# A change to a kernel

A Trainium2 kernel in Tile. Each change is traced through the code before it is run; then its result is given, and at the end why.

## The inputs

From the reference program:

~~~python
D_MODEL = 1024
BATCH = 1
SEQ = 256
DEPTH = 2
N_MIXERS = 2
HEAD_DIM = 64
A_Q_HEADS = D_MODEL // HEAD_DIM
A_KV_HEADS = A_Q_HEADS // 4
A_GROUP = A_Q_HEADS // A_KV_HEADS
WINDOW = 128
B_HEADS = D_MODEL // HEAD_DIM
BLOCK = 128
REL_BUCKETS = 32
REL_MAX_DIST = 128
D_FF = 2816
EPS = 1e-6
FORGET_BIAS_INIT = 2.0
N_A_LAYERS = (DEPTH + 1) // 2
N_B_LAYERS = DEPTH // 2
A_IN = (A_Q_HEADS + 2 * A_KV_HEADS) * HEAD_DIM
B_IN = 3 * B_HEADS * HEAD_DIM + B_HEADS
kernel_name = 'hybrid_swa_sink_fox_macaron_adaln'
_drawn_inputs = setup_inputs
def setup_inputs(seed: int = 0) -> dict:
    key = jax.random.key(seed)
    ks = jax.random.split(key, 20)
    D = D_MODEL
    def nrm(k, shape, s):
        return jax.random.normal(k, shape, jnp.float32) * s
    return {
        'x': nrm(ks[0], (BATCH, SEQ, D), 1.0),
        'c': nrm(ks[1], (BATCH, D), 1.0),
        'ada_w': nrm(ks[2], (DEPTH, D, 9 * D), 0.5 * D ** -0.5),
        'ada_b': nrm(ks[3], (DEPTH, 9 * D), 0.02),
        'norm_g': 1.0 + nrm(ks[4], (DEPTH, 3, D), 0.02),
        'ffn_w13': nrm(ks[5], (DEPTH, 2, D, 2 * D_FF), D ** -0.5),
        'ffn_w2': nrm(ks[6], (DEPTH, 2, D_FF, D), D_FF ** -0.5),
        'rel_bias': nrm(ks[7], (REL_BUCKETS, A_Q_HEADS), 0.5),
        'swa_w_in': nrm(ks[8], (N_A_LAYERS, D, A_IN), D ** -0.5),
        'swa_w_out': nrm(ks[9], (N_A_LAYERS, A_Q_HEADS * HEAD_DIM, D), (A_Q_HEADS * HEAD_DIM) ** -0.5),
        'swa_q_g': 1.0 + nrm(ks[10], (N_A_LAYERS, HEAD_DIM), 0.02),
        'swa_k_g': 1.0 + nrm(ks[11], (N_A_LAYERS, HEAD_DIM), 0.02),
        'swa_sink': nrm(ks[12], (N_A_LAYERS, A_Q_HEADS), 0.5),
        'fox_w_in': nrm(ks[13], (N_B_LAYERS, D, B_IN), D ** -0.5),
        'fox_w_out': nrm(ks[14], (N_B_LAYERS, B_HEADS * HEAD_DIM, D), (B_HEADS * HEAD_DIM) ** -0.5),
        'fox_b_f': FORGET_BIAS_INIT + nrm(ks[15], (N_B_LAYERS, B_HEADS), 0.1),
        'fox_q_g': 1.0 + nrm(ks[16], (N_B_LAYERS, HEAD_DIM), 0.02),
        'fox_k_g': 1.0 + nrm(ks[17], (N_B_LAYERS, HEAD_DIM), 0.02),
    }
def setup_inputs(seed=0):
    import zlib
    import numpy as np
    out = dict(_drawn_inputs(seed))
    spreads = {}
    factors = {'norm_g': 7.525,
     'swa_q_g': 8.0,
     'swa_k_g': 8.0,
     'swa_sink': 32.004,
     'fox_b_f': 39.192,
     'fox_q_g': 8.0,
     'fox_k_g': 8.0}
    for name, (base, spread) in spreads.items():
        noise = np.random.default_rng([zlib.crc32(name.encode()), seed]).standard_normal(out[name].shape)
        drawn = base * np.exp(spread * noise) if base else spread * noise
        out[name] = __import__('jax').numpy.asarray(drawn.astype(out[name].dtype))
    for name, factor in factors.items():
        out[name] = (out[name] * factor).astype(out[name].dtype)
    return out
~~~

## The kernel

This version passes the check below. Parts that the changes do not touch are left out, as marked.

~~~python
import bisect
import heapq
import math
import numpy as np
import concourse.bass as bass
import concourse.tile as tile
from concourse import bass_isa, mybir
F32 = mybir.dt.float32
F32R = mybir.dt.float32r
AF = mybir.ActivationFunctionType
ALU = mybir.AluOpType
PSUM = bass.MemoryType.PSUM
DRAM = bass.MemoryType.DRAM
P = 128
W = 1024
D = 1024
KT = D // P
S = 256
DFF = 2816
CH = 256
NST = 4
NCH = DFF // CH
HD = 64
NH = 16
BIG = 1.0e30
EPS = 1e-6
TAIL = 4
PACE = [(0.2, 0.95)] + [(0.0, 0.95)] * 5
WINDOW = 40e3
HOLD = 600.0
DMARG = 1368.476
BOTH = 1
AHEAD = (3, 3)
LAG = (3, 2)
NZ = (4, 2, 4, 2)
HOOK = (0, 0)
ALT = 800.0
TC = {}
# ... lines 39 to 64 left out
class Base:
    def __init__(self, pool, shape, dtype, tag, bufs, name):
        self.pool, self.shape, self.dtype, self.tag, self.bufs, self.name = pool, shape, dtype, tag, bufs, name
        self.tile, self.left, self.done, self.key, self.held = None, 0, 0.0, None, False
        self.writer, self.readers = {}, {}
        free = math.prod(shape[1:])
        self.grain = 1 if free <= 64 else 32
    def real(self):
        if self.tile is None:
            kw = {} if self.bufs is None else {"bufs": self.bufs}
            self.tile = self.pool.tile(self.shape, self.dtype, tag=self.tag, name=self.name, **kw)
        return self.tile
class View:
    def __init__(self, base, p, cols, steps):
        self.base, self.p, self.cols, self.steps = base, p, cols, steps
    @property
    def shape(self):
        return (self.p[1] - self.p[0], *self.cols.shape)
    def real(self):
        r = self.base.real()
        for f in self.steps:
            r = f(r)
        return r
    def _with(self, f, p=None, cols=None):
        return View(self.base, p or self.p, self.cols if cols is None else cols, self.steps + [f])
    def __getitem__(self, key):
        k = key if isinstance(key, tuple) else (key,)
        p = self.p
        if k[0] != slice(None):
            p = (self.p[0] + (k[0].start or 0), self.p[0] + k[0].stop)
        return self._with(lambda r: r[key], p, self.cols[k[1:]])
    def rearrange(self, pattern, **sizes):
        return self._with(lambda r: r.rearrange(pattern, **sizes), None, _rearranged(self.cols, pattern, sizes))
    def bitcast(self, dt):
        return self._with(lambda r: r.bitcast(dt))
    def unsqueeze(self, d):
        return self._with(lambda r: r.unsqueeze(d), None, np.expand_dims(self.cols, d - 1))
    def to_broadcast(self, shape):
        return self._with(lambda r: r.to_broadcast(shape), None, np.broadcast_to(self.cols, shape[1:]))
    def custom(self, f):
        return self._with(f)
    def cells(self):
        g = self.base.grain
        cc = {int(c) // g for c in np.unique(self.cols)}
        halves = [h for h in range(2) if self.p[0] < 64 * h + 64 and self.p[1] > 64 * h]
        return [(h, c) for h in halves for c in cc]
class Pool:
    def __init__(self, rec, real, bufs, psum=False):
        self.rec, self.real, self.bufs, self.psum = rec, real, bufs, psum
    def tile(self, shape, dtype, tag=None, name=None, bufs=None):
        b = Base(self.real, shape, dtype, tag or name, bufs, name)
        b.key = (id(self), b.tag)
        b.psum = self.psum
        self.rec.slots[b.key] = bufs or self.bufs
        self.rec.bases.append(b)
        cols = np.arange(math.prod(shape[1:])).reshape(shape[1:])
        return View(b, (0, shape[0]), cols, [])
# ... lines 122 to 125 left out
    def __init__(self, rec, name, real):
        self.rec, self.name, self.real = rec, name, real
    def __getattr__(self, method):
        return lambda *a, **k: self.rec.add(self.name, self.real, method, a, k)
class Recorder:
    def __init__(self):
        self.ops, self.bases, self.slots, self.pe, self.releases = [], [], {}, 0.0, []
        self.bg, self.urgent, self.paced, self.marks = False, None, None, []
    def add(self, eng, real, method, a, k):
# ... lines 135 to 140 left out
        o.start = None
        o.eng, o.deps, o.succ, o.n, o.bg, o.urgent, o.bytes = eng, {}, [], len(self.ops), self.bg, self.urgent, 0
        o.dur = self.cost(eng, method, out, ins, k, o)
        o.alts, o.port = {eng: (o.dur, o.emit)}, self.shares_port(eng, method, out, a, k)
# ... lines 145 to 147 left out
        o.bases = list({id(v.base): v.base for v in outs + ins}.values())
        dep = lambda q: q is not None and q is not o and o.deps.__setitem__(q.n, q)
        for v in ins:
            b = v.base
            for c in v.cells():
                dep(b.writer.get(c))
                b.readers.setdefault(c, {})[eng] = o
            if b.psum and eng != "PE":
                dep(b.writer.get("pe"))
                b.readers.setdefault("pe", {})[eng] = o
        for v in outs:
            b = v.base
            for c in v.cells():
                dep(b.writer.get(c))
                for q in b.readers.pop(c, {}).values():
                    dep(q)
                b.writer[c] = o
            if b.psum and eng == "PE":
                dep(b.writer.get("pe"))
                for q in b.readers.pop("pe", {}).values():
                    dep(q)
                b.writer["pe"] = o
# ... lines 170 to 176 left out
    def call(real, method, a, k):
        un = lambda v: v.real() if isinstance(v, View) else v
        return lambda: getattr(real, method)(*[un(v) for v in a], **{n: un(v) for n, v in k.items()})
    def also(self, o, engine, method, *a, **k):
        ins = [v for v in (*a[0 if "out" in k else 1:], *(v for n, v in k.items() if n not in ("out", "accum_out")))
               if isinstance(v, View)]
        dur = self.cost(engine.name, method, k.get("out", a[0] if a else None), ins, k, o)
        o.alts[engine.name] = dur, self.call(engine.real, method, a, k)
    @staticmethod
    def shares_port(eng, method, out, a, k):
        if eng == "POOL":
            return method not in ("memset", "dma_start")
        if eng != "DVE":
            return False
        n = sum(isinstance(v, View) and not v.base.psum for v in (k.get("in0"), k.get("in1")))
        return n == 2 or method in ("tensor_scalar", "tensor_copy") and not any(
            isinstance(v, View) and v.base.psum for v in (out, *a, k.get("in0")))
    @staticmethod
    def cost(eng, method, out, ins, k, o):
        n = out.cols.size if isinstance(out, View) else 1
        psum = any(v.base.psum for v in ins)
        if method == "dma_start":
            d = out if isinstance(out, View) else ins[0]
# ... lines 200 to 209 left out
        if eng == "ACT":
            return 0.8333 * n + (51 if psum else 94) + 93 * scalars
        if eng == "POOL":
            if k.get("op") == ALU.pow:
# ... lines 214 to 219 left out
        if method in ("tensor_tensor_reduce", "scalar_tensor_tensor"):
            scalars -= "accum_out" in k
        fast = method in ("tensor_scalar", "tensor_copy") and not psum
        return (0.52 if fast else 1.0417) * n + 68 + 60 * scalars
    def run(self, window=None):
        LAT = {("PE", "PE"): 0, ("ACT", "ACT"): 60, ("DVE", "DVE"): 127, ("POOL", "DVE"): 60, ("POOL", "ACT"): 75,
               ("POOL", "POOL"): 20, ("ACT", "PE"): 262, ("DVE", "PE"): 230, ("DVE", "ACT"): 128,
               ("ACT", "DVE"): 131, ("DVE", "POOL"): 155, ("ACT", "POOL"): 159}
        lat = lambda q, o: 975 if q.bytes else LAT.get((q.eng, o.eng), 198 if "PE" in (q.eng, o.eng) else 140)
        window = window or WINDOW
        ops = self.ops
        end = self.pe
# ... lines 232 to 260 left out
        def fits(o):
            need = {}
            for b in o.bases:
                if not b.held:
                    need[b.key] = need.get(b.key, 0) + 1
                    ahead = 0
                    for z in order[b.key]:
                        if z is b or ahead >= free[b.key]:
                            break
                        ahead += not z.held
# ... lines 271 to 282 left out
        for o in ops:
            o.wait, o.ready = len(o.deps), 0.0
            if not o.wait:
                heapq.heappush(pending, (0.0, o.n))
        def finish(o, t, end):
# ... lines 288 to 299 left out
            for s in o.succ:
                s.wait -= 1
                s.ready = max(s.ready, o.end + lat(o, s))
                if not s.wait:
                    heapq.heappush(pending, (s.ready, s.n))
                    heapq.heappush(events, s.ready)
        while len(done) < len(ops):
            if not events:
                raise RuntimeError("no instruction can be issued")
            t = heapq.heappop(events)
            while events and events[0] <= t:
                heapq.heappop(events)
            while pending and pending[0][0] <= t:
                o = ops[heapq.heappop(pending)[1]]
                for e in o.alts:
                    bisect.insort(avail[e], (o.due, o.n))
            while self.releases and self.releases[0][0] <= t:
                free[heapq.heappop(self.releases)[1]] += 1
            for e in engines:
                while busy[e] <= t:
                    pick = None
                    off = max(0.0, t - pes[low].at)
                    soon = [ops[n] for r, n in pending if r < t + 2600 and ops[n].eng == e] if HOLD and e != "PE" else ()
                    for i, (due, n) in enumerate(avail[e][:60]):
                        o = ops[n]
                        if e == "PE" and o.at > pes[low].at + window:
                            break
                        if o.bytes and e == "SP" and len(flight) >= 8 and flight[-8] > t:
                            break
                        if o.port and port["DVE" if e == "POOL" else "POOL"] > t:
                            continue
                        if fits(o):
                            if e != o.eng:
                                dur = o.alts[e][0]
                                back = busy[o.eng] - t
                                for d2, n2 in avail[o.eng]:
                                    if n2 == n or back > 1e4:
                                        break
                                    back += ops[n2].dur
                                if t + dur > t + max(back, 0) + o.dur + ALT:
                                    continue
                            if any(p.ready < t + o.dur and p.due < o.due and p.due + off + HOLD < t + o.dur
                                   for p in soon):
                                break
                            pick = i
                            break
                    if pick is None:
                        break
                    o = ops[avail[e].pop(pick)[1]]
                    if len(o.alts) > 1:
                        for z in o.alts:
                            if z != e:
# ... lines 352 to 354 left out
                    busy[e] = t + o.dur
                    if o.port and e in port:
                        port[e] = busy[e]
                    if e == "PE":
                        while t >= tick + 3413.3:
                            cold = active < 1400
                            active = 0.0
# ... lines 362 to 373 left out
                    heapq.heappush(events, busy[e])
                    while low < len(pes) - 1 and pes[low].start is not None:
                        low += 1
                    finish(o, t, o.end)
# ... lines 378 to 381 left out
def build(tc, nc, ap, out):
    from contextlib import ExitStack
    with ExitStack() as ctx:
        rec = Recorder()
        _build(ctx, rec, tc, nc, ap, out)
        with tc.manual_schedule():
            rec.run()
def _build(ctx, rec, tc, nc, ap, out):
    def pool(name, bufs, **kw):
        return Pool(rec, ctx.enter_context(tc.tile_pool(name=name, bufs=bufs, **kw)), bufs, kw.get("space") == PSUM)
    cp = pool("cp", 1)
    wp = pool("wp", 39)
    bp = pool("bp", 10)
    sp = pool("sp", 8)
    tp = pool("tp", 4)
    mp = pool("mp", 1)
    ps = pool("ps", 8, space=PSUM)
    dr = pool("dr", 1, space=DRAM)
    V, A, G = Engine(rec, "DVE", nc.vector), Engine(rec, "ACT", nc.scalar), Engine(rec, "POOL", nc.gpsimd)
    T, Q = Engine(rec, "PE", nc.tensor), Engine(rec, "SP", nc.sync)
    def psum():
        return ps.tile([P, 512], F32, tag="ps", name="ps")
    def pacc():
        return ps.tile([P, 512], F32, tag="ps", name="pa")
    gate = mp.tile([P, D], F32, name="gate")
# ... lines 407 to 410 left out
    x = [cp.tile([P, D], F32, name=f"x{h}") for h in range(2)]
# ... lines 412 to 414 left out
    colb = cp.tile([P, 2, 9, KT], F32, name="colb")
    A.dma_start(colb, ap["colb"])
    colb1 = cp.tile([P, 2, 3, KT], F32, name="colb1")
    gcol = cp.tile([P, 6, KT], F32, name="gcol")
    A.dma_start(gcol, ap["gcol"])
    ident = cp.tile([P, P], F32, name="ident")
# ... lines 421 to 423 left out
    mhalf = cp.tile([P, 8], F32, name="mhalf")
    G.memset(mhalf, -0.5)
    ones = cp.tile([P, P], F32, name="ones")
    G.memset(ones, 1.0)
    rec.urgent = -60e3
    A.activation(crow, crow, AF.Silu)
    cb = cp.tile([P, D], F32, name="cb")
    for i in range(2):
        pc = psum()
        T.matmul(pc, ones[0:1, :], crow[:, i * 512 : i * 512 + 512], start=True, stop=True)
        A.copy(cb[:, i * 512 : i * 512 + 512], pc)
    rec.urgent = None
    V.tensor_scalar(out=colb1, in0=colb.rearrange("p l (s m) k -> p l s m k", m=3).custom(lambda r: r[:, :, :, 1, :]),
                    scalar1=1.0, scalar2=None, op0=ALU.add)
    qkg = cp.tile([P, 2, 2], F32, name="qkg")
    sink = cp.tile([P, NH], F32, name="sink")
    msink = cp.tile([P, NH], F32, name="msink")
    bfb = cp.tile([P, NH], F32, name="bfb")
    def small_inputs():
        G.dma_start(qkg, ap["qkg"])
        V.tensor_scalar(out=qkg[:, :, 0], in0=qkg[:, :, 0], scalar1=HD ** -0.5, scalar2=None, op0=ALU.mult)
        G.dma_start(sink, ap["sink"].to_broadcast([P, NH]))
        V.tensor_scalar(out=msink, in0=sink, scalar1=-1.0, scalar2=None, op0=ALU.mult)
        G.dma_start(bfb, ap["bf"].to_broadcast([P, NH]))
    def load(src):
        t = wp.tile([P, W], F32, tag="w", name="wraw")
        t = t[:, : src.shape[-1]]
        Q.dma_start(t, src)
        return t
    def split(raw):
        n = raw.shape[-1]
        hi = wp.tile([P, W], F32R, tag="w", name="whi")[:, :n]
        lo = wp.tile([P, W], F32R, tag="w", name="wlo")[:, :n]
        A.copy(hi, raw)
        V.tensor_tensor(out=lo, in0=raw, in1=hi.bitcast(F32), op=ALU.subtract)
        return hi, lo
    plan = []
    def piece(name, *idx):
        a = ap[name]
        for t in idx:
            a = a[t]
        plan.extend((name, a[t]) for t in range(a.shape[0]))
    def plan_ffn(l, f):
        for c in range(NCH):
            if l + f > 0:
                piece("w13b", 2 * l + f - 1, c)
            elif c >= NST:
                piece("w13a", c - NST)
            piece("w2", l, f, c)
# ... lines 473 to 484 left out
    def weights(name, n):
        pieces = plan[used[0] : used[0] + n]
        used[0] += n
        assert all(p[0] in name for p in pieces)
        return [split(load(p[1])) for p in pieces]
    def mm3(o, st, mv, start, stop):
        sh, sl = st
        mh, ml = mv
        T.matmul(o, sh, mh, start=start, stop=False)
        T.matmul(o, sh, ml, start=False, stop=False)
        T.matmul(o, sl, mh, start=False, stop=stop)
    def dot(raw, acc):
        V.scalar_tensor_tensor(out=raw, in0=raw, scalar=1.0, in1=cb, op0=ALU.mult, op1=ALU.mult, accum_out=acc)
    def new_mod():
        return [tp.tile([P, KT], F32, tag=f"mod{i}", name=f"mod{i}", bufs=2) for i in range(3)]
    def mod_finish(l, m, t, k=slice(0, KT)):
        if m % 3 != 1:
            V.tensor_tensor(out=t[:, k], in0=t[:, k], in1=colb[:, l, m, k], op=ALU.add)
        elif k.stop - k.start == 1:
            V.scalar_tensor_tensor(out=t[:, k], in0=t[:, k], scalar=colb1[:, l, m // 3, k],
                                   in1=gcol[:, 3 * l + m // 3, k], op0=ALU.add, op1=ALU.mult)
        else:
            V.tensor_tensor(out=t[:, k], in0=t[:, k], in1=colb1[:, l, m // 3, k], op=ALU.add)
            V.tensor_tensor(out=t[:, k], in0=t[:, k], in1=gcol[:, 3 * l + m // 3, k], op=ALU.mult)
    def ada(l, m, t):
        for k in range(KT):
            dot(load(ap["ada"][l, m, k]), t[:, k : k + 1])
            yield
        mod_finish(l, m, t)
        if m % 3 == 2:
            sc = dr.tile([KT, P], F32, name=f"gsc{l}{m}")
            pt = psum()
            T.transpose(pt[:KT, 0:P], t, ident)
            g = tp.tile([KT, P], F32, tag="grow", name="grow", bufs=1)
            A.copy(g, pt[:KT, 0:P])
            Q.dma_start(sc, g)
            row = sc.custom(lambda r: bass.AP(tensor=r.tensor, offset=r.offset, ap=[[0, P], [1, D]]))
            Q.dma_start(gate, row)
    def new_hT():
        return [[wp.tile([P, 4, S], F32R, tag="w", name=f"hT{i}{j}") for j in range(2)] for i in range(2)]
    def hTk(hT, k, tok):
        return hT[0][k // 4][:, k % 4, tok], hT[1][k // 4][:, k % 4, tok]
    def residual(h, accs, gs, dhs, n):
        for dh in dhs:
            for a in range(0, 512, n):
                c = slice(dh * 512 + a, dh * 512 + a + n)
                t = bp.tile([P, 512], F32, tag="b", name="t")[:, :n]
                V.scalar_tensor_tensor(out=t, in0=gate[:, c], scalar=gs, in1=accs[dh][:, a : a + n],
                                       op0=ALU.mult, op1=ALU.mult)
                V.tensor_tensor(out=x[h][:, c], in0=x[h][:, c], in1=t, op=ALU.add)
                yield c
    def rstd(h):
        ss = tp.tile([P, 2], F32, tag="ss", name="ss")
        for dh in range(2):
            c = slice(dh * 512, dh * 512 + 512)
            t = bp.tile([P, 512], F32, tag="b", name="t")
            A.activation(t, x[h][:, c], AF.Square, scale=1.0 / 32.0, accum_out=ss[:, dh : dh + 1])
        u = tp.tile([P, 1], F32, tag="u", name="u")
        V.tensor_scalar(out=u, in0=ss[:, 0:1], scalar1=ss[:, 1:2], scalar2=EPS, op0=ALU.add, op1=ALU.add)
        rs = tp.tile([P, 1], F32, tag="rs", name="rs")
        G.tensor_tensor(out=rs, in0=u, in1=mhalf[:, 0:1], op=ALU.pow)
        return rs
    def norm(h, eng=None):
        rs = rstd(h)
        xn = []
        for dh in range(2):
            c = slice(dh * 512, dh * 512 + 512)
            t = bp.tile([P, 512], F32, tag="b", name="xn")
            if eng is A:
                A.activation(t, x[h][:, c], AF.Copy, scale=rs)
            else:
                V.tensor_scalar(out=t, in0=x[h][:, c], scalar1=rs, scalar2=None, op0=ALU.mult)
            xn.append(t)
        return xn
    def norm_T(h, xn, mod, hT):
        for dh in range(2):
            pt = psum()
            t = bp.tile([P, 512], F32, tag="b", name="hnat")
            for j in range(4):
                T.transpose(pt[:, j * P : j * P + P], xn[dh][:, j * P : j * P + P], ident)
            for j in range(4):
                k = 4 * dh + j
                jj = slice(j * P, j * P + P)
                if dh:
                    V.tensor_scalar(out=t[:, jj], in0=pt[:, jj], scalar1=mod[1][:, k : k + 1],
                                    scalar2=mod[0][:, k : k + 1], op0=ALU.mult, op1=ALU.add)
                else:
                    A.activation(t[:, jj], pt[:, jj], AF.Identity, scale=mod[1][:, k : k + 1],
                                 bias=mod[0][:, k : k + 1])
            tv = t.rearrange("p (a b) -> p a b", a=4)
            hi = hT[0][dh][:, :, h * P : h * P + P]
            lo = hT[1][dh][:, :, h * P : h * P + P]
            A.copy(hi, tv)
            V.tensor_tensor(out=lo, in0=tv, in1=hi.bitcast(F32), op=ALU.subtract)
    def start(hT):
        xn = [norm(0), norm(1, A)]
        xT = []
        for g in range(2):
            t = wp.tile([P, 4, S], F32, tag="w", name="xT")
            for h in range(2):
                pt = psum()
                for j in range(4):
                    T.transpose(pt[:, j * P : j * P + P], xn[h][g][:, j * P : j * P + P], ident)
                A.copy(t[:, :, h * P : h * P + P], pt.rearrange("p (a b) -> p a b", a=4))
            xT.append(t)
        banks = [[pool_() for _ in range(2)] for pool_ in (pacc, pacc, psum, psum)]
        mod = new_mod()
        def modulated(k):
            for m in range(2):
                dot(load(ap["ada"][0, m, k]), mod[m][:, k : k + 1])
                mod_finish(0, m, mod[m], slice(k, k + 1))
            t = sp.tile([P, S], F32, tag="s", name="h0")
            o = V.tensor_scalar(out=t, in0=xT[k // 4][:, k % 4, :], scalar1=mod[1][:, k : k + 1],
                                scalar2=mod[0][:, k : k + 1], op0=ALU.mult, op1=ALU.add)
            rec.also(o, A, "activation", t, xT[k // 4][:, k % 4, :], AF.Identity, scale=mod[1][:, k : k + 1],
                     bias=mod[0][:, k : k + 1])
            hi, lo = hTk(hT, k, slice(0, S))
            A.copy(hi, t)
            V.tensor_tensor(out=lo, in0=t, in1=hi.bitcast(F32), op=ALU.subtract)
        modulated(0)
        for k in range(KT):
            w = [split(load(ap["w13s"][k, i])) for i in range(NST // 2)]
            if k + 1 < KT:
                modulated(k + 1)
            for c in range(NST):
                a = (c % 2) * 512
                for h in range(2):
                    mm3(banks[c][h], hTk(hT, k, slice(h * P, h * P + P)),
                        (w[c // 2][0][:, a : a + 512], w[c // 2][1][:, a : a + 512]), k == 0, k == KT - 1)
        return banks
    def ffn(l, f, hT, pre, nT, hook, last, nb=2, tail=TAIL):
        w13 = lambda c: weights("w13a" if l + f == 0 else "w13b", 4)
        def gated(pt):
            g = sp.tile([P, 256], F32, tag="s", name="sil")
            A.activation(g, pt[:, 0:256], AF.Silu)
            V.tensor_tensor(out=g, in0=g, in1=pt[:, 256:512], op=ALU.mult)
            return g
        def finish_b(g, h, gT):
            tok = slice(h * P, h * P + P)
            pt2 = psum()
            for ft in range(2):
                T.transpose(pt2[:, ft * P : ft * P + P], g[:, ft * P : ft * P + P], ident)
            pv = pt2[:, 0:256].rearrange("p (a b) -> p a b", a=2)
            A.copy(gT[:, 0, :, tok], pv)
            V.tensor_tensor(out=gT[:, 1, :, tok], in0=pv, in1=gT[:, 0, :, tok].bitcast(F32), op=ALU.subtract)
        def chunk_b(w, h):
            pt = psum()
            tok = slice(h * P, h * P + P)
            for k in range(KT):
                hi, lo = w[k // 2]
                cc = slice((k % 2) * 512, (k % 2) * 512 + 512)
                mm3(pt, hTk(hT, k, tok), (hi[:, cc], lo[:, cc]), k == 0, k == KT - 1)
            return pt
        def chunk_a(w, gT, ft):
            pt = psum()
            for gu in range(2):
                for k in range(KT):
                    hi, lo = w[k // 2]
                    a = (k % 2) * 512 + gu * 256 + ft * P
                    mm3(pt[:, gu * 256 : gu * 256 + 256], (hi[:, a : a + P], lo[:, a : a + P]),
                        hTk(hT, k, slice(0, S)), k == 0, k == KT - 1)
            g = sp.tile([P, 256], F32, tag="s", name="sil")
            A.activation(g, pt[:, 0:256], AF.Silu)
            V.tensor_tensor(out=g, in0=g, in1=pt[:, 256:512], op=ALU.mult)
            A.copy(gT[:, 0, ft, :], g)
            V.tensor_tensor(out=gT[:, 1, ft, :], in0=g, in1=gT[:, 0, ft, :].bitcast(F32), op=ALU.subtract)
        accs = []
        def down(c, w, gT, halves, dhs=(0, 1)):
            if not accs:
                accs.extend([pacc() for _ in range(2)] for _ in range(2))
            for h in halves:
                tok = slice(h * P, h * P + P)
                for ft in range(2):
                    for dh in dhs:
                        cc = slice(dh * 512, dh * 512 + 512)
                        mm3(accs[h][dh], (gT[:, 0, ft, tok], gT[:, 1, ft, tok]), (w[ft][0][:, cc], w[ft][1][:, cc]),
                            c == 0 and ft == 0, c == NCH - 1 and ft == 1)
        pend, late = [], []
        gTs = lambda: wp.tile([P, 2, 2, S], F32R, tag="w", name="gT")
        first = len(pre)
        if pre:
            for c in range(first):
                gT = gTs()
                rec.bg = True
                for h in range(2):
                    late.append((gated(pre[c][h]), h, gT))
                rec.bg = False
                pend.append([c, None, gT])
        else:
            first = nb
            wb = []
            for c in range(nb):
                wb.append(weights("w13b", 4))
                pend.append([c, weights("w2", 2), gTs()])
            pts = [[chunk_b(wb[c], 0)] for c in range(nb - 1)]
            nT[1]()
            pts.append([chunk_b(wb[nb - 1], 0)])
            for c in range(nb):
                finish_b(gated(pts[c][0]), 0, pend[c][2])
                pts[c].append(chunk_b(wb[c], 1))
            late = [(gated(pts[c][1]), 1, pend[c][2]) for c in range(nb)]
        for c in range(first, NCH):
            if c > first or not pre:
                w = w13(c)
            else:
                for q in pend:
                    q[1] = weights("w2", 2)
                w = w13(c)
            gT = gTs()
            if l + f == 0 and c == 6:
                small_inputs()
                swa_table()
            for ft in range(2):
                chunk_a(w, gT, ft)
                while late and (ft == 1 or len(late) > 2):
                    finish_b(*late.pop(0))
            pend.append([c, weights("w2", 2), gT])
            keep = max(1, tail - (NCH - 1 - c))
            while len(pend) > keep:
                down(*pend.pop(0), (0, 1))
        for h in range(2):
            for dhs in ((0,), (1,)) if last and h == 1 else ((0, 1),):
                for i, q in enumerate(pend):
                    if h == 1 and i == HOOK[0] and not last:
                        hook()
                    down(*q, (h,), dhs)
                yield h, accs[h], dhs
    PTs, vts = [], []
    def zeroed(nv, npt):
        vts.clear()
        PTs.clear()
        for n in range(max(nv, npt)):
            for tiles, m, na, c in ((vts, nv, 4, slice(HD, 2 * HD)), (PTs, npt, 2, slice(0, P))):
                if n < m:
                    t = wp.tile([P, W], F32R, tag="w", name="zeroed")
                    G.memset(t.bitcast(F32).rearrange("p (a c) -> p a c", a=na)[:, :, c], 0.0)
                    tiles.append(t)
    def qk_norm(pj, nqk):
        sq = bp.tile([P, 512], F32, tag="b", name="sq")
        A.activation(sq[:, : nqk * HD], pj[:, : nqk * HD], AF.Square, scale=1.0 / 8.0)
        ss = tp.tile([P, 8], F32, tag="qss", name="qss")
        V.tensor_reduce(out=ss[:, :nqk], in_=sq[:, : nqk * HD].rearrange("p (a b) -> p a b", b=HD),
                        axis=mybir.AxisListType.X, op=ALU.add)
        V.tensor_scalar(out=ss[:, :nqk], in0=ss[:, :nqk], scalar1=EPS, scalar2=None, op0=ALU.add)
        rs = tp.tile([P, 8], F32, tag="qrs", name="qrs")
        G.tensor_tensor(out=rs[:, :nqk], in0=ss[:, :nqk], in1=mhalf[:, :nqk], op=ALU.pow)
        return rs
    def vt_of(g):
        return vts[g % len(vts)].rearrange("p (i t c) -> p i t c", i=2, t=2)[:, :, :, 0:192]
    def evac_v(src, vt, h):
        def o(i):
            return vt[:, i, h, :].rearrange("p (a c) -> p a c", a=3).custom(lambda r: r[:, 0:3:2, :])
        hi, lo = o(0), o(1)
        A.copy(hi, src)
        V.tensor_tensor(out=lo, in0=src, in1=hi.bitcast(F32), op=ALU.subtract)
    def evac_qk(pt, g, o):
        A.activation(o[:, 0, :], pt, AF.Copy, scale=g)
        V.scalar_tensor_tensor(out=o[:, 1, :], in0=pt, scalar=g, in1=o[:, 0, :].bitcast(F32),
                               op0=ALU.mult, op1=ALU.subtract)
        return o
    def project(w, hT, ncol, h):
        pj = psum()
        tok = slice(h * P, h * P + P)
        for k in range(KT):
            hi, lo = w[k // 2]
            cc = slice((k % 2) * ncol, (k % 2) * ncol + ncol)
            mm3(pj[:, :ncol], hTk(hT, k, tok), (hi[:, cc], lo[:, cc]), k == 0, k == KT - 1)
        return pj
    def scores(head, e, qT, kT, m0, m1, sinks):
        pS = psum()
        r = slice(e * HD, e * HD + HD)
        for h in range(2):
            tok = slice(h * P, h * P + P)
            mm3(pS[:, h * 256 : h * 256 + 256], (qT[r, 0, tok], qT[r, 1, tok]), (kT[r, 0, :], kT[r, 1, :]), True, True)
        t = bp.tile([P, 512], F32, tag="b", name="t")
        nm = tp.tile([P, 2], F32, tag="nm", name="nm")
        den = tp.tile([P, 2], F32, tag="den", name="den")
        init = msink[:, head : head + 1] if sinks else 3.0e38
        segs = ((0, 128, m0), (128, 384, m1))
        for h, (a, b, m) in enumerate(segs):
            V.tensor_tensor_reduce(out=t[:, a:b], in0=pS[:, h * 256 : h * 256 + b - a], in1=m, scale=-1.0,
                                   scalar=init, op0=ALU.add, op1=ALU.min, accum_out=nm[:, h : h + 1])
        for h, (a, b, m) in enumerate(segs):
            A.activation(t[:, a:b], t[:, a:b], AF.Exp, scale=-1.0, bias=nm[:, h : h + 1],
                         accum_out=den[:, h : h + 1])
        if sinks:
            es = tp.tile([P, 2], F32, tag="es", name="es")
            A.activation(es, nm, AF.Exp, bias=sink[:, head : head + 1])
            V.tensor_tensor(out=den, in0=den, in1=es, op=ALU.add)
        V.reciprocal(den, den)
        for h, (a, b, m) in enumerate(segs):
            V.tensor_scalar(out=t[:, a:b], in0=t[:, a:b], scalar1=den[:, h : h + 1], scalar2=None, op0=ALU.mult)
        return t
    def values(head, e, t, vt, po, OT):
        pT = pacc()
        for j, a in enumerate((256, 0, 128)):
            T.transpose(pT[:, j * P : j * P + P], t[:, a : a + P], ident)
        PT = PTs[head % len(PTs)].rearrange("p (a b) -> p a b", a=2)
        A.copy(PT[:, 0, 128:512], pT[:, 0:384])
        V.tensor_tensor(out=PT[:, 1, 128:512], in0=pT[:, 0:384], in1=PT[:, 0, 128:512].bitcast(F32), op=ALU.subtract)
        for kt in range(2):
            mv = slice(256, 512) if kt == 0 else slice(0, 256)
            vc = slice(e * HD, e * HD + P)
            mm3(po[:, 0:256], (vt[:, 0, kt, vc], vt[:, 1, kt, vc]), (PT[:, 0, mv], PT[:, 1, mv]),
                e == 0 and kt == 0, e == 1 and kt == 1)
        if e == 1:
            hp = head // 2
            if hp % 4 == 0:
                for i in range(2):
                    OT[i].append(wp.tile([P, 4, S], F32R, tag="w", name=f"OT{i}"))
            hi, lo = OT[0][hp // 4][:, hp % 4, :], OT[1][hp // 4][:, hp % 4, :]
            A.copy(hi, po[:, 0:256])
            V.tensor_tensor(out=lo, in0=po[:, 0:256], in1=hi.bitcast(F32), op=ALU.subtract)
    def attend(project_group, ngroups, maps, OT, sinks, ahead, middle):
        first = [project_group(g) for g in range(BOTH)]
        for it in first:
            next(it)
        middle()
        ready = [next(it) for it in first]
        for g in range(BOTH, ahead):
            ready.append(list(project_group(g))[1])
        lag, po, head = [], [None], 0
        def run(item):
            if item[1] == 0:
                po[0] = pacc()
            values(item[0], item[1], item[2], item[3], po[0], OT)
        for g in range(ngroups):
            for qT, kT, vt in ready[g]:
                for e in range(2):
                    m0, m1 = maps(head)
                    t = scores(head, e, qT, kT, m0, m1, sinks)
                    lag.append((head, e, t, vt))
                    if len(lag) > LAG[not sinks]:
                        run(lag.pop(0))
                    head += 1
            if g + ahead < ngroups:
                ready.append(list(project_group(g + ahead))[1])
        for it in lag:
            run(it)
    def wout(src, OT, hook):
        ws = weights(src, 8)
        accs = [[pacc() for _ in range(2)] for _ in range(2)]
        for h in range(2):
            tok = slice(h * P, h * P + P)
            for hp in range(8):
                if h == 1 and hp == HOOK[1]:
                    hook()
                hi, lo = ws[hp]
                for dh in range(2):
                    cc = slice(dh * 512, dh * 512 + 512)
                    mm3(accs[h][dh], (OT[0][hp // 4][:, hp % 4, tok], OT[1][hp // 4][:, hp % 4, tok]), (hi[:, cc], lo[:, cc]), hp == 0, hp == 7)
            yield h, accs[h], (0, 1)
    def new_OT():
        return [[], []]
    relsc = []
    def swa_table():
        oh = bp.tile([32, 384], F32, tag="b", name="oh")
        Q.dma_start(oh, ap["onehot"])
        rb = tp.tile([32, NH], F32, tag="rb", name="rb", bufs=1)
        Q.dma_start(rb, ap["rel"])
        neg = bp.tile([NH, 384], F32, tag="b", name="neg")
        Q.dma_start(neg, ap["negmask"])
        pt = psum()
        T.matmul(pt[:NH, :384], rb, oh, start=True, stop=True)
        r = bp.tile([NH, 384], F32, tag="b", name="r")
        V.tensor_tensor(out=r, in0=pt[:NH, :384], in1=neg, op=ALU.add)
        sc = dr.tile([32, NH * 384], F32, name="relsc")
        Q.dma_start(sc.custom(lambda r: r.rearrange("b (h u) -> h b u", h=NH)), r.unsqueeze(1).to_broadcast([NH, 32, 384]))
        relsc.append(sc)
    def swa_maps():
        sc = relsc[0]
        M = []
        for g in range(4):
            m = wp.tile([P, 4, 256], F32, tag="w", name="relM")
            for a in range(4):
                src = sc.custom(lambda r, g=g, a=a: bass.AP(
                    tensor=r.tensor, offset=r.offset + g * 4 * 384 + 127 - 32 * a,
                    ap=[[NH * 384 - 1, 32], [384, 4], [1, 256]]))
                Q.dma_start(m[32 * a : 32 * a + 32], src)
            M.append(m)
        return M
    def swa(hT, nT):
        OT = new_OT()
        M = []
        def group(g):
# ... lines 870 to 874 left out
            a, b = (wp.tile([P, W], F32R, tag="w", name="qkv") for _ in range(2))
            part = lambda t, c: t[:, c : c + 512].rearrange("p (i s) -> p i s", i=2)
            vt = vt_of(g)
            for h in range(2):
                if h == 1:
                    yield
                pj = project(w, hT, 384, h)
                rs = qk_norm(pj, 5)
                qn = sp.tile([P, 256], F32, tag="s", name="qn")
                V.tensor_tensor(out=qn.rearrange("p (a b) -> p a b", b=HD),
                                in0=pj[:, 0:256].rearrange("p (a b) -> p a b", b=HD),
                                in1=rs[:, 0:4].unsqueeze(2).to_broadcast([P, 4, HD]), op=ALU.mult)
                kn = sp.tile([P, 256], F32, tag="s", name="kn")
                V.tensor_scalar(out=kn[:, 0:128].rearrange("p (a b) -> p a b", b=HD),
                                in0=pj[:, 256:320].unsqueeze(1).to_broadcast([P, 2, HD]),
                                scalar1=rs[:, 4:5], scalar2=None, op0=ALU.mult)
                evac_v(pj[:, 320:384].unsqueeze(1).to_broadcast([P, 2, HD]), vt, h)
                for p2 in range(2):
# ... lines 893 to 899 left out
    def fox_maps(fl):
        b16 = bfb.unsqueeze(1).to_broadcast([P, 2, NH])
        t16 = lambda n: tp.tile([P, 2, NH], F32, tag=n, name=n, bufs=1)
        z, e, u, r, lf = t16("fz"), t16("fe"), t16("fu"), t16("fr"), t16("lf")
        V.tensor_tensor(out=z, in0=fl, in1=b16, op=ALU.add)
        V.tensor_scalar(out=r, in0=z, scalar1=-1.0, scalar2=None, op0=ALU.mult)
        V.tensor_tensor(out=e, in0=z, in1=r, op=ALU.min)
        A.activation(e, e, AF.Exp)
        V.tensor_scalar(out=u, in0=e, scalar1=1.0, scalar2=None, op0=ALU.add)
        A.activation(lf, u, AF.Ln)
        V.scalar_tensor_tensor(out=r, in0=u, scalar=-1.0, in1=e, op0=ALU.add, op1=ALU.subtract)
        V.reciprocal(u, u)
        V.tensor_tensor(out=r, in0=r, in1=u, op=ALU.mult)
        V.tensor_tensor(out=lf, in0=lf, in1=r, op=ALU.subtract)
        V.scalar_tensor_tensor(out=lf, in0=z, scalar=0.0, in1=lf, op0=ALU.min, op1=ALU.subtract)
        tri = bp.tile([P, 256], F32, tag="b", name="tri")
        Q.dma_start(tri, ap["tri"])
        pt = psum()
        T.matmul(pt[:, 0:16], tri[:, 0:128], lf[:, 0, :], start=True, stop=True)
        T.matmul(pt[:, 16:32], tri[:, 128:256], lf[:, 0, :], start=True, stop=False)
        T.matmul(pt[:, 16:32], tri[:, 0:128], lf[:, 1, :], start=False, stop=True)
        F = t16("F")
        V.tensor_copy(F, pt[:, 0:32].rearrange("p (a b) -> p a b", a=2))
        pt2 = psum()
        T.matmul(pt2[:NH, 0:256], lf[:, 0, :], tri, start=True, stop=True)
        pt3 = psum()
        T.matmul(pt3[:NH, 0:128], lf[:, 1, :], tri[:, 0:128], start=True, stop=True)
        nF = bp.tile([NH, 256], F32, tag="b", name="nF")
        nF1 = bp.tile([NH, 128], F32, tag="b", name="nF1")
        V.tensor_scalar(out=nF, in0=pt2[:NH, 0:256], scalar1=-1.0, scalar2=None, op0=ALU.mult)
        V.tensor_scalar(out=nF1, in0=pt3[:NH, 0:128], scalar1=-1.0, scalar2=None, op0=ALU.mult)
        V.tensor_tensor(out=nF[:, 128:256], in0=nF[:, 128:256], in1=nF1, op=ALU.add)
        sc = dr.tile([NH, 256], F32, name="foxsc")
        Q.dma_start(sc, nF)
        M0, M1 = [], []
        for g in range(4):
            if g % 2 == 0:
                m0 = wp.tile([P, 8, P], F32, tag="w", name="M0")
                M0.append(m0)
            m = wp.tile([P, 4, 256], F32, tag="w", name="M1")
            src = sc.custom(lambda r, g=g: bass.AP(tensor=r.tensor, offset=r.offset + g * 1024,
                                                   ap=[[0, P], [256, 4], [1, 256]]))
            Q.dma_start(m, src)
            hs = slice(g * 4, g * 4 + 4)
            mg = m0[:, (g % 2) * 4 : (g % 2) * 4 + 4, :]
            G.tensor_tensor(out=mg, in0=m[:, :, 0:128],
# ... lines 946 to 952 left out
    def fox(hT, nT):
        OT = new_OT()
        fl = tp.tile([P, 2, NH], F32, tag="fl", name="fl", bufs=1)
        M = []
        def group(j):
# ... lines 958 to 962 left out
            a = wp.tile([P, W], F32R, tag="w", name="qk")
            part = lambda c: a[:, c : c + 512].rearrange("p (i s) -> p i s", i=2)
            vt = vt_of(j)
            for h in range(2):
                if h == 1:
                    yield
                pj = project(w, hT, n, h)
                if j == 0:
                    V.tensor_copy(fl[:, h, :], pj[:, 384:400])
                rs = qk_norm(pj, 4)
                qn = sp.tile([P, 256], F32, tag="s", name="qn")
                V.tensor_tensor(out=qn.rearrange("p (a b) -> p a b", b=HD),
                                in0=pj[:, 0:256].rearrange("p (a b) -> p a b", b=HD),
                                in1=rs[:, 0:4].unsqueeze(2).to_broadcast([P, 4, HD]), op=ALU.mult)
                evac_v(pj[:, 256:384].rearrange("p (a b) -> p a b", b=HD), vt, h)
                for p2 in range(2):
# ... lines 979 to 986 left out
    def mods(i):
        l, s = subs[i]
        jobs = [(l, 3 * s + 2)]
        if i + 1 < len(subs):
            l2, s2 = subs[i + 1]
            jobs += [(l2, 3 * s2 + 1), (l2, 3 * s2)]
# ... lines 993 to 996 left out
        for l2, m in jobs:
            for _ in ada(l2, m, mod[m % 3]):
                n += 1
                rec.paced = i, n / (8 * len(jobs))
        rec.paced = None
        return mod
    hT = new_hT()
    pre, nT = start(hT), ()
    for i, (l, s) in enumerate(subs):
        last = i == len(subs) - 1
        mod = mods(i)
        xn, hN = [], None if last else new_hT()
        nN = [lambda h=h, hN=hN, xn=xn, mod=mod: norm_T(h, xn[h], mod, hN) for h in range(2)]
        hook = (lambda: None) if last else nN[0]
        if s == 1:
            gen = wout("fwout" if l else "swout", (fox if l else swa)(hT, nT), hook)
        else:
            gen = ffn(l, s // 2, hT, pre, nT, hook, last)
            pre = ()
        for h, accs, dhs in gen:
            for c in residual(h, accs, 1.0 if s == 1 else 0.5, dhs, 256 if len(dhs) == 1 else 512):
                if last:
                    Q.dma_start(out[h][:, c], x[h][:, c])
            if not last:
                xn.append(norm(h))
        hT, nT = hN, nN
def _layout(inputs):
    import numpy as np
# ... lines 1025 to 1027 left out
    a["c"] = f["c"]
    a["ada"] = f["ada_w"].transpose(0, 2, 1).reshape(2, 9, KT, P, D)
    a["colb"] = f["ada_b"].reshape(2, 9, KT, P).transpose(3, 0, 1, 2)
    a["gcol"] = f["norm_g"].reshape(6, KT, P).transpose(2, 0, 1)
    w13 = (f["ffn_w13"].reshape(4, 4, 2, P, 2, NCH, CH).transpose(0, 5, 1, 3, 2, 4, 6).reshape(4, NCH, 4, P, W))
    a["w13a"], a["w13b"] = w13[0, NST:], w13[1:]
    ws = f["ffn_w13"][0, 0].reshape(KT, P, 2, NCH, CH).transpose(0, 3, 1, 2, 4)[:, :NST]
    a["w13s"] = ws.reshape(KT, NST // 2, 2, P, 2 * CH).transpose(0, 1, 3, 2, 4).reshape(KT, NST // 2, P, W)
    a["w2"] = f["ffn_w2"].reshape(2, 2, NCH, 2, P, D)
    a["rel"] = f["rel_bias"]
# ... lines 1038 to 1067 left out
def kernel(**inputs):
    import concourse.bacc as bacc
    from concourse.bass_utils import run_bass_kernel_spmd
    arrays = _layout(inputs)
    nc = bacc.Bacc("TRN2", target_bir_lowering=False, num_devices=1)
    aps = {n: nc.dram_tensor(f"in_{n}", a.shape, mybir.dt.from_np(a.dtype), kind="ExternalInput").ap()
           for n, a in arrays.items()}
    out = nc.dram_tensor("out_y", (2, P, D), F32, kind="ExternalOutput").ap()
    with tile.TileContext(nc, **TC) as tc:
        build(tc, nc, aps, out)
    r = run_bass_kernel_spmd(nc, [{f"in_{n}": a for n, a in arrays.items()}], core_ids=[0])
    return r.results[0]["out_y"].reshape(1, S, D)
~~~

## The check

Each version is built for the chip and then run in the instruction-level simulator with its race detector on. The run must end, and the outputs must be finite and agree with the reference within bounds. A version can fail by a data race, a semaphore race, a deadlock, NaN or inf, wrong values, a read of memory that it has not written, or a refusal by the build. The simulator fills memory that was never written with NaN and refuses most reads of bytes that still belong to an earlier tile. Tile gives a tile its slot at its first write; tiles of one tag take their slots in the order in which the code first writes them, while other ready work may be reordered; a deadlock over slots is found when the kernel is built. The race detector takes semaphore waits and drains, with what follows from them, as order. Queue order serves between TensorE's matmuls and transposes, except in the row-tile case below; on another engine it does not order a compute instruction's write after an earlier compute instruction's read, whatever the distance. It also counts as data races, when nothing orders them, two engines on one PSUM bank and 32-partition quadrant, reads included; two matmuls from different row tiles of one tiling mode into one bank and quadrant; and two Pool instructions in which different Q7 cores both read or both write the same 16 partitions, the cores being counted from each operand's start partition. A wait on an engine's compute instruction covers its earlier compute instructions. Most reads of SBUF or PSUM bytes last written under another tensor's name are refused, padding included.

## Change 1, to the kernel above

~~~diff
--- before.py
+++ after.py
@@ -635,19 +635,6 @@
                 cc = slice((k % 2) * 512, (k % 2) * 512 + 512)
                 mm3(pt, hTk(hT, k, tok), (hi[:, cc], lo[:, cc]), k == 0, k == KT - 1)
             return pt
-        def chunk_a(w, gT, ft):
-            pt = psum()
-            for gu in range(2):
-                for k in range(KT):
-                    hi, lo = w[k // 2]
-                    a = (k % 2) * 512 + gu * 256 + ft * P
-                    mm3(pt[:, gu * 256 : gu * 256 + 256], (hi[:, a : a + P], lo[:, a : a + P]),
-                        hTk(hT, k, slice(0, S)), k == 0, k == KT - 1)
-            g = sp.tile([P, 256], F32, tag="s", name="sil")
-            A.activation(g, pt[:, 0:256], AF.Silu)
-            V.tensor_tensor(out=g, in0=g, in1=pt[:, 256:512], op=ALU.mult)
-            A.copy(gT[:, 0, ft, :], g)
-            V.tensor_tensor(out=gT[:, 1, ft, :], in0=g, in1=gT[:, 0, ft, :].bitcast(F32), op=ALU.subtract)
         accs = []
         def down(c, w, gT, halves, dhs=(0, 1)):
             if not accs:
@@ -694,14 +681,17 @@
             if l + f == 0 and c == 6:
                 small_inputs()
                 swa_table()
-            for ft in range(2):
-                chunk_a(w, gT, ft)
-                while late and (ft == 1 or len(late) > 2):
+            for h in range(2):
+                pt = chunk_b(w, h)
+                while late and (len(late) < 4 or len(late) > 6 - 2 * h):
                     finish_b(*late.pop(0))
+                late.append((gated(pt), h, gT))
             pend.append([c, weights("w2", 2), gT])
             keep = max(1, tail - (NCH - 1 - c))
             while len(pend) > keep:
                 down(*pend.pop(0), (0, 1))
+        while late:
+            finish_b(*late.pop(0))
         for h in range(2):
             for dhs in ((0,), (1,)) if last and h == 1 else ((0, 1),):
                 for i, q in enumerate(pend):
~~~

### Trace

1. The diff, hunk by hunk.
- Hunk 1 removes `chunk_a`, which made `gT` for one `ft` over both token halves with weights stationary. One PSUM tile (tag `ps`), one `sil` tile (tag `s`) and the writes of `gT[:, 0/1, ft, :]` per call go with it.
- Hunk 2a replaces the `for ft` loop by `for h in range(2)`: `pt = chunk_b(w, h)`, a conditional drain of `late` through `finish_b`, then `late.append((gated(pt), h, gT))`.
- Hunk 2b adds `while late: finish_b(*late.pop(0))` after the chunk loop. The lines `pend.append`, `keep` and `down` are unchanged.

2. Removal of `chunk_a`: is any caller left, and is `gT` still filled in full? The only call was in the replaced loop. `finish_b` writes `gT[:, 0, :, tok]` and `gT[:, 1, :, tok]` for both `ft` of one half, so two calls, h = 0 and h = 1, cover the 2 x 2 x 256 columns. Coverage is equal, provided both calls come before the reader.

3. Operand shapes of `chunk_b` in its new place. The stationary operand is `hTk(hT, k, tok)`, [128, 128]; the moving operand is `hi[:, cc]`, 512 columns of one half of a `W` = 1024 piece. `_layout` orders each row of `w13` as (k parity, gate/up, 256), so columns 0:256 are the gate and 256:512 the up part. The output is 512 fp32, which is one 2 KiB bank, the limit that the Trainium skill's page on PSUM gives for one matmul. `gated` then reads `pt[:, 0:256]` and `pt[:, 256:512]`, [token, feature], and `finish_b` transposes [128, 128] blocks into [feature, token], which is what `down` takes as stationary. The layout is correct. `start` is on k = 0 only, over one whole bank of its own, so no other group's bits are cleared.

4. Name and visibility: does `pt` in the loop clash? Inside `ffn`, `pt` becomes a local of the generator, while `gated`, `chunk_b` and `finish_b` each use their own parameter or local. No clash.

5. The drain, case without `pre` (every FFN but the first; `nb` = 2). On entry `late` holds 2 entries: (c0, h1), (c1, h1). For c = 2, h = 0: length 2 < 4, so both are popped; length 1 < 4 and the list runs empty. Append gives 1. For h = 1: length 1 < 4, popped, so (c2, h0) is finished; append gives [(c2, h1)]. `pend` is [0, 1, 2] and `keep` = max(1, 4 - 8) = 1, so `down` runs on 0 and 1, both complete.
- Middle trip, c = 6: on entry `late` = [(c5, h1)], popped at h = 0. `down` takes chunk 5, complete.
- Last trip, c = 10: `late` = [(c10, h1)] at the end, `keep` = 4, and chunk 10 stays in `pend`. The new `while late` finishes it before the tail's `down`. This case closes.

6. The drain, case with `pre` (layer 0, first FFN). `start` returns `banks` of `NST` = 4 chunks with 2 halves each, so `first` = 4 and the loop `late.append((gated(pre[c][h]), h, gT))` leaves 8 entries: c0h0, c0h1, c1h0, c1h1, c2h0, c2h1, c3h0, c3h1. None of the four `gT` tiles has been written: `finish_b` alone writes them.
- c = 4, h = 0: the condition is length < 4 or length > 6. Lengths 8 and 7 pop c0h0 and c0h1; length 6 satisfies neither, so the loop stops. Append c4h0: 7.
- c = 4, h = 1: the condition is length < 4 or length > 4. Lengths 7, 6 and 5 pop c1h0, c1h1 and c2h0; at length 4 the loop stops. Append c4h1: 5.
- `late` is now [c2h1, c3h0, c3h1, c4h0, c4h1].

7. Do the readers hold back for these? `pend` is [0, 1, 2, 3, 4]. `keep = max(1, tail - (NCH - 1 - c))` = max(1, 4 - 6) = 1. `while len(pend) > keep: down(*pend.pop(0), (0, 1))` therefore runs `down` for chunks 0, 1, 2 and 3. Chunks 0 and 1 are complete. For chunk 2, `down` with h = 1 reads `gT[:, 0, ft, 128:256]` and `gT[:, 1, ft, 128:256]`, whose only writer, `finish_b` for c2h1, has not been recorded. For chunk 3 both halves are unwritten.

8. Could the recorder repair the order? For an input, `add` runs `dep(b.writer.get(c))` for each cell. With no writer recorded for these cells, the lookup gives None, and `dep` ignores None. The later `finish_b` copy, as a writer, does `for q in b.readers.pop(c, {}).values(): dep(q)`, so it is placed after the matmul. The order read before write is thus enforced, not merely possible. The before version drained with `ft == 1` as an unconditional term, leaving `late` empty ahead of `down`; the new condition has a resting length of 4.

9. Does the deficit heal? c = 5: 5 at h = 0 (no pop), append 6; at h = 1 two pops, c2h1 and c3h0; append 5. Left: c3h1, c4h0, c4h1, c5h0, c5h1. `down` takes chunk 4, wholly unwritten. The lag stays at two to three chunks through c = 7. At c = 8 `keep` rises to 2 and at c = 9 to 3, so fewer reads occur, but the early ones are done.

10. What do those bytes hold? `gT` comes from `wp`, tag `w`, 39 slots shared with `wraw`, `whi`, `wlo`, `hT` and `xT`. In `start` alone, each k takes 2 weight pieces of 3 tiles plus 2 `ada` loads, so 8 x 8 = 64 tiles, beyond 39; slots have been reused before chunk 4. Chunk 2's tile has a slot from c2h0's copy, and its columns for h = 1 still belong to an earlier tile or were never written. Chunk 3's tile has no write at all when its first reader is emitted. Either way it is a read of unwritten or foreign bytes.

11. Remaining places: `sil` slots. Eight are live after `pre`; a ninth is requested only after 2 pops have recorded transposes that release the first ones, and peak length later is 6 or 7. PSUM: the eight `pre` banks are freed by `gated`, then 4 accumulators plus 4 working banks fit 8. Whether `fits`, partly left out, would object to a base first taken by a reader cannot be told from the printed lines; no slot cycle shows, since the late write waits on the read and not the reverse.

12. Weighing. The certain fault, on every schedule, is `down` for chunks 2 and 3 at c = 4 in the first FFN reading `gT` before `finish_b` writes it. The expected failure is a refused read of never-written memory or of another tile's bytes; NaN reaching the output, or a builder complaint about a tile with no slot, are the lesser alternatives.

Verdict before the run: it reads memory that it has not written, or goes out of bounds (chance of passing: 2 in 100).

### Result

The version read memory that it had not written, or went out of bounds.

~~~text
RuntimeError: Attempt to read data for sbuf tensor gT_758 (id: 167) accessed memory that's potentially conflicting with
  - wraw_529 (line 75, 
~~~

## Trying a fix

Steps 6 to 8 found this fault. The refused read is of `gT_758`, whose bytes may still belong to `wraw_529`; the message is cut at "(line 75,". The length limit `6 - 2 * h` leaves pieces of chunks 2 and 3 queued, so the second half must drain everything before `down`.

~~~diff
--- before.py
+++ after.py
@@ -684,5 +684,5 @@
             for h in range(2):
                 pt = chunk_b(w, h)
-                while late and (len(late) < 4 or len(late) > 6 - 2 * h):
+                while late and (h == 1 or len(late) < 4 or len(late) > 6):
                     finish_b(*late.pop(0))
                 late.append((gated(pt), h, gT))
~~~

At c = 4 the queue goes 8, 6, 7, then empties before c4h1 is appended; `down` reads only chunks 0 to 3, all written. Later, c's second half is finished at h = 0 of c + 1. The ninth `sil` still follows two recorded releases. Seven `finish_b` calls in a row cycle through PSUM banks without being held together. The chief remaining risk is a slot deadlock among the 39 `w` slots, hidden until now; it looks small. Chance of passing: 90 in 100.

The patched version passed the check.

The pass confirms the cure: every half that `down` reads is now finished first. It was not run on a chip. "must drain everything before `down`" is too strong: c4h0 could have stayed queued, since `keep` = 1 holds chunk 4. For c = 10 there is no c + 1; the added `while late` finishes it. The patch gives up spreading the first backlog over later chunks. No slot deadlock came. The printed code shows no other place to mend.

## Why change 1 failed

The deciding rule is write before read in recorded order: `dep(b.writer.get(c))` finds no writer for a piece still queued, so the matmul gets no dependency on the copy that is to fill it. It comes from the printed part of `add`. Before the change, the term `ft == 1` emptied `late` ahead of `down` in each chunk. A chip would be harmed (not run): the matmul would take stale bytes into the sum.

The trace in hindsight. The forecast was right. Steps 6 and 7 decided it, and their counts hold on recount: five pops at c = 4 leave five entries queued while `down` takes chunks 0 to 3. Step 8's dependency argument follows from the printed part of `add`.

On step 10's alternative, the message lists an earlier tile, `wraw_529`, as potentially in conflict with the bytes read; it does not tell which chunk's tile `gT_758` is. It also settles step 11's doubt about `fits`, which is partly left out, as the build produced a program and the read was what was refused. The lesser alternatives in step 12 did not come first. The patched version passed, so no second fault was hidden behind this one in that version.

To carry over. When a change turns an immediate write into a queue with a resting length, count the queue at the first iteration from its largest initial fill, and check that every entry is drained before the code emits the consumer of its tile.
